# A change to a kernel

A Trainium2 kernel in raw Bass. Each change is traced through the code before it is run; then its result is given, and at the end why.

## The inputs

From the reference program:

~~~python
D_MODEL = 1024
BATCH = 1
SEQ = 512
DEPTH = 2
N_HEADS = 8
Q_LORA = 256
KV_LORA = 128
QK_NOPE = 64
QK_ROPE = 32
QK_DIM = QK_NOPE + QK_ROPE
V_DIM = 64
ATTN_WIDTH = N_HEADS * V_DIM
ROPE_THETA = 10000.0
Q_BLOCK = 128
D_SSM = 512
GROUP_CH = 16
N_GROUPS = D_SSM // GROUP_CH
STATE = 64
DT_MIN = 0.001
DT_MAX = 0.1
D_FF = ((8 * D_MODEL + 3 * 256 - 1) // (3 * 256)) * 256
IN_COLS = Q_LORA + KV_LORA + QK_ROPE + D_SSM + 2 * D_MODEL
EPS = 1e-6
kernel_name = "mla_s5_gated_hybrid_encoder"
_drawn_inputs = setup_inputs
def setup_inputs(seed: int = 0) -> dict:
    key = jax.random.key(seed)
    ks = jax.random.split(key, 32)
    def nrm(k, shape, fan_in):
        return jax.random.normal(k, shape, jnp.float32) * (fan_in ** -0.5)
    def gain(k, shape):
        return 1.0 + 0.02 * jax.random.normal(k, shape, jnp.float32)
    L = DEPTH
    n_idx = jnp.arange(STATE, dtype=jnp.float32)
    lam_re = -0.5 + 0.01 * jax.random.normal(ks[15], (L, 2, N_GROUPS, STATE), jnp.float32)
    lam_im = math.pi * n_idx + 0.01 * jax.random.normal(ks[16], (L, 2, N_GROUPS, STATE), jnp.float32)
    log_dt = jax.random.uniform(ks[17], (L, 2, N_GROUPS), jnp.float32,
                                minval=math.log(DT_MIN), maxval=math.log(DT_MAX))
    return {
        "x": jax.random.normal(ks[0], (BATCH, SEQ, D_MODEL), jnp.float32),
        "norm1_g": gain(ks[1], (L, D_MODEL)),
        "w_in": nrm(ks[2], (L, D_MODEL, IN_COLS), D_MODEL),
        "q_lat_g": gain(ks[3], (L, Q_LORA)),
        "w_uq": nrm(ks[4], (L, Q_LORA, N_HEADS * QK_DIM), Q_LORA),
        "kv_lat_g": gain(ks[5], (L, KV_LORA)),
        "w_uk": nrm(ks[6], (L, KV_LORA, N_HEADS * QK_NOPE), KV_LORA),
        "w_uv": nrm(ks[7], (L, KV_LORA, N_HEADS * V_DIM), KV_LORA),
        "q_norm_g": gain(ks[8], (L, QK_DIM)),
        "k_norm_g": gain(ks[9], (L, QK_DIM)),
        "w_attn_up": nrm(ks[10], (L, ATTN_WIDTH, D_MODEL), ATTN_WIDTH),
        "ssm_lam_re": lam_re,
        "ssm_lam_im": lam_im,
        "ssm_log_dt": log_dt,
        "ssm_b_re": nrm(ks[11], (L, 2, N_GROUPS, STATE, GROUP_CH), 2 * GROUP_CH),
        "ssm_b_im": nrm(ks[12], (L, 2, N_GROUPS, STATE, GROUP_CH), 2 * GROUP_CH),
        "ssm_c_re": nrm(ks[13], (L, 2, N_GROUPS, GROUP_CH, STATE), 2 * STATE),
        "ssm_c_im": nrm(ks[14], (L, 2, N_GROUPS, GROUP_CH, STATE), 2 * STATE),
        "ssm_d": jax.random.normal(ks[18], (L, D_SSM), jnp.float32),
        "w_glu": nrm(ks[19], (L, D_SSM, 2 * D_MODEL), D_SSM),
        "w_o": nrm(ks[20], (L, D_MODEL, D_MODEL), D_MODEL),
        "norm2_g": gain(ks[21], (L, D_MODEL)),
        "w_ffn_gate": nrm(ks[22], (L, D_MODEL, D_FF), D_MODEL),
        "w_ffn_up": nrm(ks[23], (L, D_MODEL, D_FF), D_MODEL),
        "w_ffn_down": nrm(ks[24], (L, D_FF, D_MODEL), D_FF),
    }
def setup_inputs(seed=0):
    import zlib
    import numpy as np
    out = dict(_drawn_inputs(seed))
    spreads = {}
    factors = {'norm1_g': 7.756,
     'q_lat_g': 8.0,
     'kv_lat_g': 8.0,
     'q_norm_g': 8.0,
     'k_norm_g': 8.0,
     'ssm_lam_re': 8.0,
     'ssm_b_re': 3.269,
     'ssm_b_im': 3.287,
     'ssm_c_re': 3.261,
     'ssm_c_im': 3.247,
     'norm2_g': 2.679}
    for name, (base, spread) in spreads.items():
        noise = np.random.default_rng([zlib.crc32(name.encode()), seed]).standard_normal(out[name].shape)
        drawn = base * np.exp(spread * noise) if base else spread * noise
        out[name] = jnp.asarray(drawn.astype(out[name].dtype))
    for name, factor in factors.items():
        out[name] = (out[name] * factor).astype(out[name].dtype)
    return out
~~~

## The kernel

This version passes the check below. Parts that the changes do not touch are left out, as marked.

~~~python
from contextlib import ExitStack
import numpy as np
import concourse.bass as bass
from concourse import mybir
ALU = mybir.AluOpType
ACT = mybir.ActivationFunctionType
AX = mybir.AxisListType
F32 = mybir.dt.float32
F32R = mybir.dt.float32r
P = 128
D_MODEL, SEQ, DEPTH = 1024, 512, 2
HEADS, QK, NOPE, ROPE, VD = 8, 96, 64, 32, 64
Q_LORA, KV_LORA = 256, 128
D_SSM, GCH, STATE = 512, 16, 64
D_FF = ((8 * D_MODEL + 3 * 256 - 1) // (3 * 256)) * 256
EPS = 1e-6
THETA = 10000.0
KT = D_MODEL // P
TT = SEQ // P
QC, LC = Q_LORA // P, (Q_LORA + KV_LORA) // P
LAT = Q_LORA + KV_LORA + ROPE
HALF = ROPE // 2
PAIRS = HEADS // 2
UNITS = 2 * TT
FB = D_FF // P
CHUNK = P // GCH
NCH = SEQ // CHUNK
BLOCKS = D_SSM // P
BG = P // GCH
PG = BG // 2
C8 = PG * 2
NPW = CHUNK + 1
KW = (2 * CHUNK - 1) * GCH
HC = D_MODEL // 2
S_U, S_LAT, S_GATE, S_ATT, S_UP, S_GLU, S_WO, S_FFN, S_DOWN = 0, 4, 8, 24, 28, 32, 40, 48, 92
SLABS = 116
RING = 4
STAGES = 2
AHEAD = 3
DOWN_SLABS = 12
C32 = BLOCKS * C8
PAR = 3 * C32 + 2 * C32 * GCH
DEEP = 3
QKV = 2 * (QK + NOPE + VD)
QKC = 2 * (QK + NOPE)
GCOLS = 2 * KT + LC
SM_SCALE = 1.0 / float(np.sqrt(QK))
MAGIC = 12582912.0
TWO_PI = 2 * np.pi
PI_A, PI_B = 6.28125, 0.00193500518798828125
PI_C = TWO_PI - PI_A - PI_B
PI_IN = 3.1415925
def build(nc, xT, stream, gcols, gqk, grows, dskip, params, cmat, rope, ident_in, out):
    with ExitStack() as ctx:
        def sem(name):
            return ctx.enter_context(nc.semaphore(name))
        def sb(name, shape, dt=F32):
            return ctx.enter_context(nc.sbuf_tensor(name, shape, dt))
        X = sb("X", [P, KT, SEQ])
# ... lines 60 to 71 left out
        SS = sb("SS", [P, SEQ])
        RS = sb("RS", [P, SEQ])
# ... lines 74 to 81 left out
        KD = sb("KD", [GCH, BG * GCH])
        KR = sb("KR", [P, TT, ROPE])
# ... lines 84 to 87 left out
        ARENA = 109 * 1024
        ctx.enter_context(nc.sbuf_tensor("arena", [P, ARENA // 4 + 8], F32))
        class Region:
            def __init__(self, at):
                self.at = at
            def take(self, name, shape, dt=F32):
                size = int(np.prod(shape[1:])) * 4
                size = (size + 31) // 32 * 32
                assert self.at + size <= ARENA, (name, self.at, size)
                t = nc.alloc_sbuf_tensor_at(name, shape, dt, offset=arena_at + self.at)
                self.at += size
                return t
        XGB = KT * SEQ * 4 * 2
# ... lines 101 to 113 left out
        LZ = r.take("LZ", [P, TT, LAT])
        U = r.take("U", [P, BG, NCH])
        Call = r.take("Call", [P, BLOCKS, 2, C8 * GCH])
        rot = r.take("rot", [P, 3, C32])
        pwc = r.take("pwc", [P, 2, C32, NPW])
        pwi = r.take("pwi", [P, 2, C32, CHUNK])
        BB = r.take("BB", [P, 2, C32, GCH])
        BBb = r.take("BBb", [P, 2, C8, GCH])
        tmpp = r.take("tmpp", [P, 2, C8 // 2, P])
        BPI = r.take("BPI", [P, 2, C8, P])
        work_at = r.at
        work = r.take("work", [P, 2, C8 * NPW * GCH])
        in_at = r.at
        InT = r.take("InT", [P, 2, C8, P])
        CP = r.take("CP", [P, 2, C8, NPW * GCH])
        TR = r.take("TR", [P, 2, C8, NCH])
        decay = r.take("decay", [P, C8, NCH])
        S = r.take("S", [P, 2, C8, NCH])
        Toep = r.take("Toep", [P, BG, P])
        Kf = Region(work_at).take("Kf", [GCH, BG, KW])
        r2 = Region(in_at)
        RV = r2.take("RV", [P, 2, C8 * NCH])
        RT = r2.take("RT", [P, 2, C8 * NCH])
# ... lines 137 to 142 left out
        uT = Region(r.at - BG * P * 4).take("uT", [P, CHUNK, NCH])
        r2 = Region(r.at - BG * P * 4 - C8 * NCH * 8 - C8 * NCH * 12)
        lsq = r2.take("lsq", [P, TT, LAT])
        ssm_end = r.at
# ... lines 147 to 151 left out
        QW = r.take("QW", [P, TT, 2, QK])
        KW_ = r.take("KW_", [P, TT, 2, QK])
# ... lines 154 to 177 left out
        u_scr = nc.dram_tensor("u_scr", [BLOCKS, CHUNK, P, NCH], F32).ap()
        y_scr = nc.dram_tensor("y_scr", [BLOCKS, P, SEQ], F32).ap()
        ps = ctx.enter_context(nc.psum_tensor("ps", [P, 8, SEQ], F32))
# ... lines 181 to 219 left out
        k_ready = sem("k_ready")
        toep_loaded = sem("toep_loaded")
        v_ps = sem("v_ps")
        s_ready = sem("s_ready")
        y_done = sem("y_done")
        y_copied = sem("y_copied")
        yt_ps = sem("yt_ps")
# ... lines 227 to 268 left out
        TURN = ((0, 0), (2, 1), (1, 6), (3, 7))
        block = ctx.enter_context(nc.Block())
        @block.sync
        def _(sp):
            for k in range(KT):
                sp.dma_start(X[:, k, :], xT[k]).then_inc(x_loaded, 16)
                if k < STAGES:
                    sp.dma_start(stage[:, k, :], stream[k]).then_inc(staged[k], 16)
            with sp.Fori(1, DEPTH * SLABS // STAGES) as i:
                for s in range(STAGES):
                    sp.wait_ge(wl_ready, STAGES * i + (s + 1 - STAGES))
# ... lines 280 to 285 left out
        def _(pool):
# ... lines 287 to 289 left out
            def remainder(n, s):
                pool.wait_ge(wh_ready, n + 1)
                pool.wait_ge(slab_done, n + 1)
                pool.tensor_tensor(wl[:, s, :], stage[:, s % STAGES, :], wh[:, s, :].bitcast(F32),
                                   ALU.subtract).then_inc(wl_ready, 1)
            with pool.Fori(0, DEPTH) as l:
                for n in range(S_GATE):
                    remainder(SLABS * l + n, n % RING)
                with pool.Fori(0, BLOCKS) as b:
                    for half in range(2):
                        if half == 0:
                            pool.wait_ge(pow_ready, l + 1)
                            pool.wait_ge(inT_ps, BLOCKS * l + b + 1)
                            pool.sem_inc(pool_entered, 1)
                        c0 = C8 // 2 * half
                        sh = [P, C8 // 2, CHUNK, GCH]
                        cols = bass.ds(C8 * b + c0, C8 // 2)
                        o = [BPI[:, r, c0:c0 + C8 // 2, :].rearrange("p c (s g) -> p c s g", g=GCH) for r in range(2)]
                        w = [pwi[:, r, cols, :][:, :, :, None].broadcast_to(sh) for r in range(2)]
                        a = [BB[:, r, cols, :][:, :, None, :].broadcast_to(sh) for r in range(2)]
                        t = [tmpp[:, r].rearrange("p c (s g) -> p c s g", g=GCH) for r in range(2)]
                        pool.tensor_tensor(o[0], a[0], w[0], ALU.mult)
# ... lines 312 to 322 left out
                def normed(n):
                    pool.wait_ge(qk_inv, n + 1)
                    pool.sem_inc(pool_entered, 1)
                    r2 = [ast[:, c, :].rearrange("p (t h) -> p t h", h=2) for c in range(2)]
                    pool.tensor_tensor(QW[:], qkv[:, :, 0:2 * QK].rearrange("p t (h q) -> p t h q", h=2),
                       r2[0][:, :, :, None].broadcast_to([P, TT, 2, QK]), ALU.mult)
                    pool.tensor_tensor(KW_[:, :, :, 0:NOPE], qkv[:, :, 2 * QK:QKC].rearrange("p t (h q) -> p t h q", h=2),
                       r2[1][:, :, :, None].broadcast_to([P, TT, 2, NOPE]), ALU.mult)
                    pool.tensor_tensor(KW_[:, :, :, NOPE:QK], KR[:, :, None, :].broadcast_to([P, TT, 2, ROPE]),
                       r2[1][:, :, :, None].broadcast_to([P, TT, 2, ROPE]), ALU.mult)
                    pool.drain()
                def rotated():
                    q1, q2 = QW[:, :, :, NOPE:NOPE + HALF], QW[:, :, :, NOPE + HALF:QK]
                    cs = [ctab[:, c, :, None, :].broadcast_to([P, TT, 2, HALF]) for c in range(4)]
                    for o, a, w in ((0, q1, cs[0]), (1, q2, cs[1]), (2, q2, cs[2]), (3, q1, cs[3])):
                        pool.tensor_tensor(rt[:, o], a, w, ALU.mult)
                    pool.drain()
                    pool.tensor_tensor(q1, rt[:, 0], rt[:, 1], ALU.subtract)
                    pool.tensor_tensor(q2, rt[:, 2], rt[:, 3], ALU.add)
                    pool.drain().then_inc(qk_ready, 1)
                def v_rest(n):
                    pool.wait_ge(vh_ready, n + 1)
                    pool.tensor_tensor(vl[:], qkv[:, :, QKC:QKV], vh[:].bitcast(F32), ALU.subtract).then_inc(v_ready, 1)
                normed(PAIRS * l)
                rotated()
                v_rest(PAIRS * l)
                with pool.Fori(0, PAIRS - 1) as hp:
                    normed(PAIRS * l + hp + 1)
                    rotated()
                    v_rest(PAIRS * l + hp + 1)
                with pool.Fori(0, (SLABS - S_UP) // RING) as i:
                    for s in range(RING):
                        remainder(SLABS * l + S_UP + RING * i + s, s)
        @block.scalar
        def _(act):
            def copy(o, i, **kw):
                return act.activation(o, i, ACT.Copy, **kw)
            def split(l, n, j):
                act.wait_ge(staged[j % STAGES], 16 * (SLABS // STAGES * l + 1) + 8 * (n - j % STAGES))
                act.wait_ge(slab_done, SLABS * l + n + 1)
                copy(wh[:, j, :], stage[:, j % STAGES, :]).then_inc(wh_ready, 1)
# ... lines 364 to 366 left out
            act.sem_inc(y_sent, 16)
            act.sem_inc(toep_loaded, 128)
            with act.Fori(0, DEPTH) as l:
                act.wait_ge(slab_done, RING + SLABS * l)
                act.dma_start(gcol[:], gcols[l]).then_inc(gain_loaded, 16)
# ... lines 372 to 420 left out
                act.wait_ge(u_sent, 64 * l + 64)
                with act.Fori(0, BLOCKS) as b:
                    act.dma_start(U[:].rearrange("p g k -> p (g k)"),
                                  u_scr[b].rearrange("s (c g) k -> (s c) (g k)", g=BG)).then_inc(u_loaded, 16)
# ... lines 425 to 430 left out
                    for j in range(4):
                        split(l, S_GATE + AHEAD + 4 * b + j, (AHEAD + j) % RING)
                        if j == 1:
# ... lines 434 to 440 left out
                            for s in range(CHUNK):
                                at = (CHUNK - 1 - s) * GCH
                                act.dma_start(Toep[s * GCH:(s + 1) * GCH, :, :], Kf[:, :, at:at + P])\
                                   .then_inc(toep_loaded, 16)
                        if j == 3:
                            act.wait_ge(y_done, BLOCKS * l + b + 2)
                            for gi in range(2):
                                last = copy(Yb[:].rearrange("k s (g c) -> k g s c", c=GCH)[:, gi::2, :, :],
# ... lines 449 to 462 left out
                def raw(n, t):
                    act.wait_ge(qkv_ps, TT * n + t + 1)
                    copy(qkv[:, t, :], ps[:, 6 + t % 2, 0:QKV]).then_inc(qkv_copied, 1)
                def squares(n):
                    act.wait_ge(qkv_copied, TT * n + TT)
                    act.activation(qks[:], qkv[:, :, 0:QKC], ACT.Square).then_inc(qk_sq, 1)
                def root(n):
                    act.wait_ge(qk_ss, n + 1)
                    act.activation(ast[:], ast[:], ACT.Sqrt, bias=eps[:], scale=1.0 / QK).then_inc(qk_rms, 1)
                def turned(n):
                    for i, (c, bank) in enumerate(TURN):
                        act.wait_ge(qkT_ps, 4 * n + i + 1)
                        copy(qkTh[:, c, :], ps[0:QK, bank, :], scale=gcol2[:, c // 2:c // 2 + 1]).then_inc(qkTh_ready, 1)
# ... lines 476 to 516 left out
                turned(PAIRS * l)
                with act.Fori(0, PAIRS - 1) as hp:
                    units(hp, False)
                units(PAIRS - 1, True)
                act.wait_ge(o_ready, PAIRS * l + PAIRS + 1)
                act.wait_ge(y_sent, 16 * (BLOCKS * l + BLOCKS + 1))
                act.dma_start(yT[:].rearrange("p b s k -> p b (s k)"),
                              y_scr.rearrange("b p n -> p b n")).then_inc(y_loaded, 16)
                for j in range(4):
# ... lines 526 to 530 left out
                    act.activation(gel[:, j % 2, :].rearrange("p (k s) -> p s k", s=CHUNK), yT[:, j, :, :],
                                   ACT.Gelu_apprx_tanh).then_inc(gelu_ready, 1)
                with act.Fori(0, KT // 4) as i:
                    for j in range(4):
                        m = 4 * i + j
# ... lines 536 to 538 left out
                        act.activation(sig[:, j % 2, :], ps[:, 5 + 2 * (j % 2), :], ACT.Sigmoid).then_inc(sig_ready, 1)
                with act.Fori(0, KT // 4) as i:
                    for j in range(4):
                        m = 4 * i + j
                        split(l, S_WO + AHEAD + m, (AHEAD + j) % RING)
                        act.wait_ge(xm_ready, KT * l + m + 5)
                        act.wait_ge(x2_ready, KT * l + m + 1)
                        copy(xg2h[:, m, :], X[:, m, :], scale=gcol[:, bass.ds(m + KT, 1)])
                        act.activation(sq[:, j % 2, :], X[:, m, :], ACT.Square).then_inc(x2h_ready, 1)
                act.wait_ge(stat_ready, 2 * l + 2)
                act.activation(RS[:], ps[:, 0, :], ACT.Sqrt, bias=eps[:], scale=1.0 / D_MODEL).then_inc(rms_ready, 1)
                with act.Fori(0, FB // 2) as i:
                    for j in range(4):
                        split(l, S_FFN + AHEAD + 4 * i + j, (AHEAD + j) % RING)
                        if j % 2:
# ... lines 554 to 557 left out
                            copy(hidh[:, 2 * i + b, :], hid[:, b, :]).then_inc(hidh_ready, 1)
                with act.Fori(0, 5) as i:
                    for j in range(4):
                        split(l, S_DOWN + AHEAD + 4 * i + j, (AHEAD + j) % RING)
                split(l, SLABS - 1, RING - 1)
        @block.vector
        def _(dve):
            tt, ts, stt, cp = dve.tensor_tensor, dve.tensor_scalar, dve.scalar_tensor_tensor, dve.tensor_copy
            MUL, ADD, SUB = ALU.mult, ALU.add, ALU.subtract
            def complex_product(o, a, b, t):
                tt(o[0], a[0], b[0], MUL)
                tt(o[1], a[0], b[1], MUL)
                tt(t[0], a[1], b[1], MUL)
                tt(t[1], a[1], b[0], MUL)
                dve.drain()
                tt(o[0], o[0], t[0], SUB)
                return tt(o[1], o[1], t[1], ADD)
            for s, n in ((gate_free, 2), (o_ready, 1), (up_free, 4), (mix_ready, 2), (xm_ready, 4), (x2_ready, 2), (ffn_free, 2)):
                dve.sem_inc(s, n)
            dve.wait_ge(x_loaded, 16 * KT)
            dve.sem_inc(x_ready, KT)
            with dve.Fori(0, DEPTH) as l:
                for k in range(KT):
                    dve.wait_ge(xh_ready, KT * l + k + 1)
                    stt(xgl[:, k, :], X[:, k, :], gcol[:, k:k + 1], xgh[:, k, :].bitcast(F32), MUL, SUB)
                    if k == 0:
                        cp(SS[:], sq[:, 0, :]).then_inc(xg_ready, 1)
                    else:
                        tt(SS[:], SS[:], sq[:, k % 2, :], ADD).then_inc(xg_ready, 1)
                    dve.drain()
                f = lambda i, n=1: small[:, i, :] if n == 1 else small[:, i:i + n, :]
                lre, lim = par[:, 0:C32], par[:, C32:2 * C32]
                Bv = par[:, 3 * C32:PAR].rearrange("p (r c g) -> p r c g", r=2, c=C32)
                dve.wait_ge(dt_ready, l + 1)
                tt(f(1), lre, f(0), MUL)
                tt(f(13), lim, f(0), MUL)
                dve.drain()
                ts(f(14), f(13), float(CHUNK), None, MUL)
                dve.drain()
                ts(f(15, 2), f(13, 2), 1.0 / TWO_PI, MAGIC, MUL, ADD)
                dve.drain()
                ts(f(15, 2), f(15, 2), MAGIC, None, SUB)
                dve.drain()
                for c in (PI_A, PI_B, PI_C):
                    stt(f(13, 2), f(15, 2), -c, f(13, 2), MUL, ADD)
                    dve.drain()
                ts(f(3, 2), f(13, 2), PI_IN, -PI_IN, ALU.min, ALU.max)
                dve.drain()
                ts(f(5, 2), f(3, 2), -1.0, None, MUL)
                dve.drain()
                tt(f(5, 2), f(5, 2), f(3, 2), ALU.min)
                dve.drain()
                ts(f(5, 2), f(5, 2), TWO_PI / 4, None, ADD).then_inc(ang_ready, 1)
                dve.wait_ge(rms_ready, 2 * l + 1)
                dve.reciprocal(RS[:], RS[:]).then_inc(rs_ready, 1)
                dve.drain()
                for j in range(4):
                    dve.wait_ge(slab_done, RING + SLABS * l + S_U + j + 1)
                    if j:
                        dve.wait_ge(u_sent, 64 * l + 16 * j)
                    tt(uT[:].rearrange("p s k -> p k s"), ps[:, j, :].rearrange("p (k s) -> p k s", s=CHUNK),
                       RS[:].rearrange("p (k s) -> p k s", s=CHUNK), MUL).then_inc(u_taken, 1)
                    if j == 1:
                        dve.wait_ge(rcol_ps, l + 1)
                        cp(rscol[:], ps[:, 5, 0::P]).then_inc(rcol_ready, 1)
                        dve.wait_ge(trig_ready, l + 1)
                        tt(f(17), f(7), f(11), MUL)
                        tt(f(18), f(7), f(9), MUL)
                        tt(f(20), lre, lre, MUL)
                        tt(f(21), lim, lim, MUL)
                        dve.drain()
                        ts(f(19), f(17), 1.0, None, SUB)
                        tt(f(20), f(20), f(21), ADD)
                        dve.drain()
                        dve.reciprocal(f(20), f(20))
                        tt(f(22), f(19), lre, MUL)
                        tt(f(23), f(18), lim, MUL)
                        tt(f(24), f(18), lre, MUL)
                        tt(f(25), f(19), lim, MUL)
                        dve.drain()
                        tt(f(22), f(22), f(23), ADD)
                        tt(f(24), f(24), f(25), SUB)
                        dve.memset(pwr[:, 0, :, 0], 1.0)
                        dve.memset(pwr[:, 1, :, 0], 0.0)
                        cp(pwr[:, :, :, 1], f(17, 2))
                        dve.drain()
                        tt(f(22), f(22), f(20), MUL)
                        tt(f(24), f(24), f(20), MUL)
                        for m in (1, 2, 4):
                            w = [pwr[:, r, :, m:m + 1].broadcast_to([P, C32, m]) for r in range(2)]
                            a = [pwr[:, r, :, 1:m + 1] for r in range(2)]
                            o = [pwr[:, r, :, m + 1:2 * m + 1] for r in range(2)]
                            t = [work[:, r, 0:C32 * m].rearrange("p (c m) -> p c m", m=m) for r in range(2)]
                            complex_product(o, a, w, t)
                            dve.drain()
                        w = [f(22 + 2 * r)[:, :, None].broadcast_to([P, C32, GCH]) for r in range(2)]
                        t = [work[:, r, 0:C32 * GCH].rearrange("p (c g) -> p c g", g=GCH) for r in range(2)]
                        complex_product([BB[:, 0], BB[:, 1]], [Bv[:, 0], Bv[:, 1]], w, t)
                        for r in range(2):
                            cp(pwi[:, r, 0::2, :], pwr[:, r, 0::2, CHUNK - 1::-1])
                            cp(pwi[:, r, 1::2, :], pwr[:, r, 1::2, 0:CHUNK])
                            cp(pwc[:, r, 0::2, :], pwr[:, r, 0::2, :])
                            last = cp(pwc[:, r, 1::2, :], pwr[:, r, 1::2, ::-1])
                        dve.drain().then_inc(pow_ready, 1)
                dve.wait_ge(lat_rms, l + 1)
                dve.reciprocal(lst[:], lst[:])
                kr = LZ[:, :, LC * P:LAT]
                tt(kr, kr, grow[:, 1:2, :].broadcast_to([P, TT, ROPE]), MUL)
                dve.drain()
                for t in range(TT):
                    ts(LZ[:, t, 0:Q_LORA], LZ[:, t, 0:Q_LORA], lst[:, 0, t:t + 1], None, MUL)
                    ts(LZ[:, t, Q_LORA:LC * P], LZ[:, t, Q_LORA:LC * P], lst[:, 1, t:t + 1], None, MUL)
                k1_, k2_ = LZ[:, :, LC * P:LC * P + HALF], LZ[:, :, LC * P + HALF:LAT]
                cos, sin = csb[:, 0, :, :], csb[:, 1, :, :]
                for o, a, b in ((0, k1_, cos), (1, k2_, sin), (2, k2_, cos), (3, k1_, sin)):
                    tt(krt[:, o, :, :], a, b, MUL)
                dve.drain()
                tt(KR[:, :, 0:HALF], krt[:, 0, :, :], krt[:, 1, :, :], SUB)
                tt(KR[:, :, HALF:ROPE], krt[:, 2, :, :], krt[:, 3, :, :], ADD)
                for o, trig, g in ((0, cos, 0), (1, sin, 1), (2, cos, 1), (3, sin, 0)):
                    tt(ctab[:, o, :, :], trig, grow[:, 0:1, g * HALF:(g + 1) * HALF].broadcast_to([P, TT, HALF]), MUL)
                dve.drain().then_inc(latn_ready, 1)
                def gate(b, j):
                    dve.wait_ge(slab_done, RING + SLABS * l + S_GATE + 4 * b + (j + 1))
                    tt(gates[:, 4 * b + j, :], ps[:, j % 2, :], RS[:], MUL).then_inc(gate_free, 1)
                with dve.Fori(0, BLOCKS) as b:
                    cols = bass.ds(C8 * b, C8)
                    cp(TR[:, 0, :, 0], rot[:, 2, cols])
                    cp(TR[:, 1, :, 0], rot[:, 1, cols])
                    cp(decay[:], rot[:, 0, cols][:, :, None].broadcast_to([P, C8, NCH]))
                    dve.drain()
                    dve.memset(decay[:, :, 0], 0.0)
                    m = 1
                    while m < NCH:
                        w = [TR[:, r, :, m - 1:m].broadcast_to([P, C8, m]) for r in range(2)]
                        a = [TR[:, r, :, 0:m] for r in range(2)]
                        o = [TR[:, r, :, m:2 * m] for r in range(2)]
                        t = [work[:, r, 0:C8 * m].rearrange("p (c m) -> p c m", m=m) for r in range(2)]
                        if m == 1:
                            dve.wait_ge(toep_loaded, 128 * (BLOCKS * l + b + 1))
                        complex_product(o, a, w, t)
                        dve.drain()
                        m *= 2
                    sh = [P, C8, NPW, GCH]
                    o = [CP[:, r].rearrange("p c (s g) -> p c s g", g=GCH) for r in range(2)]
                    w = [pwc[:, r, cols, :][:, :, :, None].broadcast_to(sh) for r in range(2)]
                    a = [Call[:, bass.ds(b, 1), r, :].rearrange("p o (c g) -> p (o c) g", g=GCH)[:, :, None, :]
                         .broadcast_to(sh) for r in range(2)]
                    t = [work[:, r, :].rearrange("p (c s g) -> p c s g", s=NPW, g=GCH) for r in range(2)]
                    tt(t[0], a[1], w[1], MUL)
                    tt(t[1], a[1], w[0], MUL)
                    dve.wait_ge(y_done, BLOCKS * l + b + 1)
                    tt(o[0], a[0], w[0], MUL)
                    tt(o[1], a[0], w[1], MUL)
                    cp(BBb[:], BB[:, :, cols, :])
                    dve.drain()
                    c0, c1 = (CP[:, r].rearrange("p c q -> p (c q)") for r in range(2))
                    tt(c0, c0, work[:, 0, :], SUB)
                    stt(c1, c1, -1.0, work[:, 1, :], MUL, SUB).then_inc(cp_ready, 1)
                    gate(b, 0)
                    dve.drain()
                    dve.wait_ge(v_ps, BLOCKS * l + b + 1)
                    T0, T1 = (TR[:, r].rearrange("p c k -> p (c k)") for r in range(2))
                    tt(RV[:, 0, :], ps[:, 2, :], T0, MUL)
                    tt(RV[:, 1, :], ps[:, 3, :], T0, MUL)
                    tt(RT[:, 0, :], ps[:, 3, :], T1, MUL)
                    tt(RT[:, 1, :], ps[:, 2, :], T1, MUL)
                    dve.drain()
                    tt(RV[:, 0, :], RV[:, 0, :], RT[:, 0, :], ADD)
                    tt(RV[:, 1, :], RV[:, 1, :], RT[:, 1, :], SUB)
                    dve.drain()
                    dec = decay[:].rearrange("p c k -> p (c k)")
                    for r in range(2):
                        dve.tensor_tensor_scan(RT[:, r, :], dec, RV[:, r, :], 0.0, MUL, ADD)
                    dve.memset(S[:, :, 0::2, 0], 0.0)
                    dve.memset(S[:, :, 1::2, NCH - 1], 0.0)
                    dve.drain()
                    tt(RV[:, 0, :], RT[:, 0, :], T0, MUL)
                    tt(RV[:, 1, :], RT[:, 1, :], T0, MUL)
                    dve.drain()
                    tt(RT[:, 0, :], RT[:, 0, :], T1, MUL)
                    tt(RT[:, 1, :], RT[:, 1, :], T1, MUL)
                    dve.drain()
                    for r, op in ((0, SUB), (1, ADD)):
                        a, b_ = (w.rearrange("p (c k) -> p c k", k=NCH) for w in (RV[:, r, :], RT[:, 1 - r, :]))
                        tt(S[:, r, 0::2, 1:NCH], a[:, 0::2, 0:NCH - 1], b_[:, 0::2, 0:NCH - 1], op)
                        last = tt(S[:, r, 1::2, 0:NCH - 1], a[:, 1::2, NCH - 2::-1], b_[:, 1::2, NCH - 2::-1], op)
                    last.then_inc(s_ready, 1)
                    dve.wait_ge(k_copied, BLOCKS * l + b + 1)
                    mid = (CHUNK - 1) * GCH
                    kd = KD[:].rearrange("p (g c) -> p g c", c=GCH)
                    tt(kd, ident[0:GCH, None, 0:GCH].broadcast_to([GCH, BG, GCH]),
                       dsk[:, bass.ds(BG * (BLOCKS * l + b), BG)][:, :, None].broadcast_to([GCH, BG, GCH]), MUL)
                    for gi in range(2):
                        kv = ps[0:GCH, 4 + 2 * gi:6 + 2 * gi, :].rearrange("p b (h c) -> p (b h) c", h=2)
                        tt(Kf[:, gi::2, mid:P], Kf[:, gi::2, mid:P], kv[:, :, 0:GCH], ADD)
                    dve.drain()
                    tt(Kf[:, :, mid:P], Kf[:, :, mid:P], kd, ADD).then_inc(k_ready, 1)
                    gate(b, 1)
                    gate(b, 2)
                    gate(b, 3)
                    dve.drain()
                dve.wait_ge(latTh_ready, l + 1)
                for c in range(LC):
                    last = stt(latTl[:, c, :], ps[:, 5 + c, :], gcol[:, 2 * KT + c:2 * KT + c + 1],
                               latTh[:, c, :].bitcast(F32), MUL, SUB)
                last.then_inc(latT_ready, 1)
                def sums(n):
                    dve.wait_ge(qk_sq, n + 1)
                    dve.tensor_reduce(ast[:, 0, :], qks[:, :, 0:2 * QK].rearrange("p t (h q) -> p t h q", h=2),
                                      AX.X, ADD)
                    dve.tensor_reduce(ast[:, 1, :], qks[:, :, 2 * QK:QKC].rearrange("p t (h q) -> p t h q", h=2),
                                      AX.X, ADD)
                    dve.drain()
                    k2 = ast[:, 1, :].rearrange("p (t h) -> p t h", h=2)
                    tt(k2, k2, kss[:, :, None].broadcast_to([P, TT, 2]), ADD).then_inc(qk_ss, 1)
                def inverse(n):
                    dve.wait_ge(qk_rms, n + 1)
                    dve.reciprocal(ast[:], ast[:]).then_inc(qk_inv, 1)
                def turned(n):
                    for i, (c, bank) in enumerate(TURN):
                        dve.wait_ge(qkTh_ready, 4 * n + (i + 1))
                        stt(qkTl[:, c, :], ps[0:QK, bank, :], gcol2[:, c // 2:c // 2 + 1],
                            qkTh[:, c, :].bitcast(F32), MUL, SUB).then_inc(qkT_ready, 1)
                def output(hp):
                    dve.wait_ge(oh_ready, PAIRS * l + hp + 1)
                    tt(oTl[0:VD, hp, :], ps[0:VD, 4, :], oTh[0:VD, hp, :].bitcast(F32), SUB)
                    tt(oTl[VD:P, hp, :], ps[VD:P, 5, :], oTh[VD:P, hp, :].bitcast(F32), SUB).then_inc(o_ready, 1)
                def units(hp, first=False, last=False):
                    n = PAIRS * l + hp
                    for u in range(UNITS + 2):
                        at = UNITS * n + u
                        if u < UNITS:
                            e = u % DEEP
                            dve.wait_ge(score_ps, at + 1)
                            dve.reduce_max(mxs[:, e:e + 1], ps[:, u % 2, :], AX.X)
                            dve.drain()
                            ts(nmx[:, e:e + 1], mxs[:, e:e + 1], -SM_SCALE, None, MUL).then_inc(max_ready, 1)
                        if 1 <= u <= UNITS:
                            e = (u - 1) % DEEP
                            dve.wait_ge(exp_ready, at)
                            dve.reciprocal(prc[:, e:e + 1], psm[:, e:e + 1])
                            dve.drain()
                            ts(prob[:, e, :], prob[:, e, :], prc[:, e:e + 1], None, MUL).then_inc(prob_ready, 1)
                        if u == 1 and not first:
                            output(hp - 1)
                        if u >= 2:
                            v = u - 2
                            o = (slice(None), v // 2 % 2, slice(None), slice(v % 2 * P, (v % 2 + 1) * P))
                            dve.wait_ge(pTh_ready, at - 1)
                            tt(pTl[o], ps[:, 2 + v % 2, :].rearrange("p (t q) -> p t q", q=P),
                               pTh[o].bitcast(F32), SUB).then_inc(pT_ready, 1)
                        if not last:
                            if u == 1 + TT:
                                sums(n + 1)
                            if u == 2 + TT:
                                inverse(n + 1)
                    if not last:
                        turned(n + 1)
                sums(PAIRS * l)
                inverse(PAIRS * l)
                turned(PAIRS * l)
                units(0, first=True)
                with dve.Fori(1, PAIRS - 1) as hp:
                    units(hp)
                units(PAIRS - 1, last=True)
                output(PAIRS - 1)
                dve.wait_ge(gate_done, 2 * KT * l + 2 * KT)
                for j in range(4):
                    dve.wait_ge(slab_done, RING + SLABS * l + S_UP + j + 1)
                    for c in range(2):
                        m = 2 * j + c
                        tt(gates[:, m, :], gates[:, m, :], ps[:, 2 * (j % 2) + c, :], MUL).then_inc(up_free, 1)
                    dve.wait_ge(gelu_ready, BLOCKS * l + j + 1)
                    cp(gyh[:, j, :], gel[:, j % 2, :])
                    dve.drain()
                    tt(gyl[:, j, :], gel[:, j % 2, :], gyh[:, j, :].bitcast(F32), SUB).then_inc(gy_ready, 1)
                with dve.Fori(0, KT // 4) as i:
                    for j in range(4):
                        m = 4 * i + j
                        mx = mix[:, j % 2, :]
                        dve.drain()
                        dve.wait_ge(sig_ready, KT * l + m + 1)
                        tt(mx, ps[:, 4 + 2 * (j % 2), :], sig[:, j % 2, :], MUL)
                        dve.drain()
                        tt(mx, mx, gates[:, KT + m, :], MUL)
                        dve.drain()
                        tt(mx, mx, gates[:, m, :], ADD)
                        dve.drain()
                        cp(mixh[:, m, :], mx)
                        dve.drain()
                        tt(mixl[:, m, :], mx, mixh[:, m, :].bitcast(F32), SUB).then_inc(mix_ready, 1)
                dve.memset(SS[:], 0.0)
                with dve.Fori(0, KT // 4) as i:
                    for j in range(4):
                        m = 4 * i + j
                        dve.wait_ge(slab_done, RING + SLABS * l + S_WO + 1 + m)
                        tt(X[:, m, :], X[:, m, :], ps[:, j, :], ADD).then_inc(xm_ready, 1)
                        dve.drain()
                        dve.wait_ge(x2h_ready, KT * l + m + 1)
                        stt(xg2l[:, m, :], X[:, m, :], gcol[:, bass.ds(m + KT, 1)], xg2h[:, m, :].bitcast(F32), MUL, SUB)
                        tt(SS[:], SS[:], sq[:, j % 2, :], ADD).then_inc(x2_ready, 1)
                dve.wait_ge(rms_ready, 2 * l + 2)
                dve.reciprocal(RS[:], RS[:]).then_inc(rs_ready, 1)
                dve.drain()
                with dve.Fori(0, FB // 2) as i:
                    for b in range(2):
                        at = FB * l + 2 * i + (b + 1)
                        dve.wait_ge(slab_done, RING + SLABS * l + S_FFN + 4 * i + (2 * b + 1))
                        tt(act1[:, b, :], ps[:, 4 + 2 * b, :], RS[:], MUL).then_inc(gn_ready, 1)
                        dve.wait_ge(slab_done, RING + SLABS * l + S_FFN + 4 * i + (2 * b + 2))
                        tt(act2[:], ps[:, 5 + 2 * b, :], RS[:], MUL).then_inc(ffn_free, 1)
                        dve.drain()
                        dve.wait_ge(silu_ready, at)
                        tt(hid[:, b, :], act1[:, b, :], act2[:], MUL).then_inc(hid_ready, 1)
                        dve.drain()
                        dve.wait_ge(hidh_ready, at)
                        tt(hidl[:, 2 * i + b, :], hid[:, b, :], hidh[:, 2 * i + b, :].bitcast(F32), SUB)\
                            .then_inc(hidl_ready, 1)
                for h in range(2):
                    dve.wait_ge(slab_done, RING + SLABS * l + S_DOWN + DOWN_SLABS * (h + 1))
                    for c in range(KT // 2):
                        m = KT // 2 * h + c
# ... lines 881 to 883 left out
        def _(pe):
            def products(o, wt, x, start, stop):
                pe.matmul(o, wt[0], x[0], start=start, stop=False)
                pe.matmul(o, wt[0], x[1], start=False, stop=False)
                return pe.matmul(o, wt[1], x[0], start=False, stop=stop)
            def weight(s, a, n):
                return wh[:, s, a:a + n], wl[:, s, a:a + n]
            def enter():
                pe.sem_inc(entered, 1)
            pe.sem_inc(slab_done, RING)
            pe.sem_inc(y_done, 1)
            pe.sem_inc(inT_ps, 1)
            pe.wait_ge(const_loaded, 48)
            pe.wait_ge(const_set, 1)
            with pe.Fori(0, DEPTH) as l:
                def ready(n):
                    pe.wait_ge(wl_ready, SLABS * l + n + 1)
                for j in range(4):
# ... lines 902 to 908 left out
                    if j == 0:
                        pe.matmul(ps[:, 4, :], ones[:], SS[:], start=True, stop=True).then_inc(stat_ready, 1)
                    if j == 1:
                        pe.wait_ge(rs_ready, 2 * l + 1)
# ... lines 913 to 927 left out
                enter()
                with pe.Fori(0, BLOCKS) as b:
                    nb = BLOCKS * l + b + 1
                    def gate(j):
                        ready(S_GATE + 4 * b + j)
                        pe.wait_ge(gate_free, 2 * KT * l + 4 * b + (j + 1))
                        for k in range(KT):
                            last = products(ps[:, j % 2, :], weight(j, k * P, P), (xgh[:, k, :], xgl[:, k, :]),
                                            k == 0, k == KT - 1)
                        last.then_inc(slab_done, 1)
                    pe.wait_ge(bpi_ready, 2 * nb)
                    for r in range(2):
                        for c in range(C8):
                            last = pe.transpose(ps[:, 4 + 2 * r + c // 4, (c % 4) * P:(c % 4 + 1) * P],
                                                BPI[:, r, c, :], ident[:])
# ... lines 943 to 947 left out
                    for q in range(PG):
                        for gi in range(2):
                            for d in range(2):
                                c = 2 * q + d
                                rhs = U[:, 2 * q + gi, ::-1] if d else U[:, 2 * q + gi, :]
                                for r in range(2):
                                    last = pe.matmul(ps[gi * STATE:(gi + 1) * STATE, 2 + r, c * NCH:(c + 1) * NCH],
                                                     InT[:, r, c, gi * STATE:(gi + 1) * STATE], rhs,
                                                     start=True, stop=True)
                    last.then_inc(v_ps, 1)
                    pe.wait_ge(cp_ready, nb)
# ... lines 959 to 970 left out
                    gate(2)
                    pe.wait_ge(toep_loaded, 128 * (nb + 1))
                    pe.wait_ge(s_ready, nb)
                    enter()
                    for gi in range(2):
                        h = slice(gi * STATE, (gi + 1) * STATE)
                        for q in range(PG):
                            o = ps[0:NCH, 2 + gi, q * P:(q + 1) * P]
                            pe.matmul(o, U[:, 2 * q + gi, :], Toep[:, 2 * q + gi, :], start=True, stop=False)
                            for d in range(2):
                                c = 2 * q + d
                                at = (1 - d) * GCH
                                for r in range(2):
                                    last = pe.matmul(o, S[h, r, c, :], CP[h, r, c, at:at + P], start=False,
                                                     stop=(d == 1 and r == 1))
                    last.then_inc(y_done, 1)
                    gate(3)
                    pe.wait_ge(y_copied, nb)
# ... lines 989 to 1002 left out
                def qkv_tile(hp, t):
# ... lines 1004 to 1014 left out
                    last = products(o[:, 2 * QK:QKV], (latTh[:, QC, tok], latTl[:, QC, tok]),
                                    [w[:, 4 * QK:4 * QK + 2 * P] for w in wp], True, True)
                    last.then_inc(qkv_ps, 1)
                def turn(n):
                    pe.wait_ge(qk_ready, n + 1)
                    pe.sem_inc(slab_done, 1)
                    for c, bank in TURN:
                        for t in range(TT):
                            last = pe.transpose(ps[0:QK, bank, t * P:(t + 1) * P], (QW, KW_)[c // 2][:, t, c % 2, :],
                                                ident[:])
                        last.then_inc(qkT_ps, 1)
                def units(hp, last_pair):
                    n = PAIRS * l + hp
                    for u in range(UNITS + 3):
                        at = UNITS * n + u
                        if u < UNITS:
# ... lines 1031 to 1035 left out
                            products(ps[:, u % 2, :], (qkTh[:, h, tok], qkTl[:, h, tok]),
                                     (qkTh[:, 2 + h, :], qkTl[:, 2 + h, :]), True, True).then_inc(score_ps, 1)
                        if not last_pair and 1 <= u <= TT:
                            if u == 1:
# ... lines 1040 to 1066 left out
                turn(PAIRS * l)
                with pe.Fori(0, PAIRS - 1) as hp:
                    units(hp, False)
                units(PAIRS - 1, True)
                pe.wait_ge(o_ready, PAIRS * l + PAIRS + 1)
                for j in range(4):
# ... lines 1073 to 1080 left out
                enter()
                with pe.Fori(0, KT // 4) as i:
                    for j in range(4):
                        ready(S_GLU + 4 * i + j)
# ... lines 1085 to 1091 left out
                enter()
                with pe.Fori(0, KT // 4) as i:
                    for j in range(4):
                        ready(S_WO + 4 * i + j)
# ... lines 1096 to 1100 left out
                pe.wait_ge(x2_ready, KT * l + KT + 2)
                pe.matmul(ps[:, 0, :], ones[:], SS[:], start=True, stop=True).then_inc(stat_ready, 1)
                with pe.Fori(0, FB // 2) as i:
                    for j in range(4):
                        ready(S_FFN + 4 * i + j)
# ... lines 1106 to 1125 left out
def lay_out(x, norm1_g, w_in, q_lat_g, w_uq, kv_lat_g, w_uk, w_uv, q_norm_g, k_norm_g,
            w_attn_up, ssm_lam_re, ssm_lam_im, ssm_log_dt, ssm_b_re, ssm_b_im, ssm_c_re,
            ssm_c_im, ssm_d, w_glu, w_o, norm2_g, w_ffn_gate, w_ffn_up, w_ffn_down):
    L = DEPTH
    def cols(w, n):
        _, k, m = w.shape
        return w.reshape(L, k // P, P, m // n, n).transpose(0, 3, 2, 1, 4)
    stream = np.zeros((L, SLABS, P, 1024), np.float32)
    def put(at, n, parts, col=0):
        parts = parts.reshape(L, n, P, -1)
        stream[:, at:at + n, :, col:col + parts.shape[-1]] = parts
    w_u = w_in[:, :, LAT:LAT + D_SSM].reshape(L, D_MODEL, BLOCKS, BG, GCH).transpose(0, 1, 2, 4, 3)
    put(S_U, 4, cols(w_u.reshape(L, D_MODEL, D_SSM), P))
    put(S_LAT, 4, w_in[:, :, :LAT].reshape(L, 4, 2, P, LAT).transpose(0, 1, 3, 2, 4))
    put(S_GATE, 2 * KT, cols(w_in[:, :, LAT + D_SSM:], P))
    put(S_ATT, PAIRS, cols(w_uq, 2 * QK))
    put(S_ATT, PAIRS, cols(w_uk, P), 4 * QK)
    put(S_ATT, PAIRS, cols(w_uv, P), 4 * QK + P)
    put(S_UP, 4, cols(w_attn_up, 2 * P))
    glu = np.concatenate([cols(w_glu[:, :, :D_MODEL], P), cols(w_glu[:, :, D_MODEL:], P)], -1)
    put(S_GLU, KT, glu)
    put(S_WO, KT, cols(w_o, P))
    put(S_FFN, 2 * FB, np.stack([cols(w_ffn_gate, P), cols(w_ffn_up, P)], 2))
    down = w_ffn_down.reshape(L, FB, P, 2, HC).transpose(0, 3, 2, 1, 4)
    for h in range(2):
# ... lines 1151 to 1154 left out
    def column(g):
        return g.reshape(L, -1, P).transpose(0, 2, 1)
# ... lines 1157 to 1161 left out
    def state(a):
        a = a.reshape((L, 2, BLOCKS, PG, 2, STATE, -1))
        return a.transpose(0, 4, 5, 2, 3, 1, 6).reshape(L, P, BLOCKS, -1)
# ... lines 1165 to 1176 left out
def kernel(**inputs):
    import concourse.bacc as bacc
    from concourse.bass_utils import run_bass_kernel_spmd
    data = lay_out(**{k: np.asarray(v) for k, v in inputs.items()})
    nc = bacc.Bacc("TRN2", target_bir_lowering=False, num_devices=1)
    arrays, args = {}, []
    for name, a in data.items():
        a = np.ascontiguousarray(a)
        arrays[f"in_{name}"] = a
        args.append(nc.dram_tensor(f"in_{name}", a.shape, mybir.dt.from_np(a.dtype), kind="ExternalInput").ap())
    args.append(nc.dram_tensor("out_x", (KT, P, SEQ), F32, kind="ExternalOutput").ap())
# ... lines 1188 to 1191 left out
~~~

## The check

Each version is built for the chip and then run in the instruction-level simulator with its race detector on. The run must end, and the outputs must be finite and agree with the reference within bounds. A version can fail by a data race, a semaphore race, a deadlock, NaN or inf, wrong values, a read of memory that it has not written, or a refusal by the build. The simulator fills memory that was never written with NaN and refuses most reads of bytes that still belong to an earlier tile.

## Change 1, to the kernel above

~~~diff
--- before.py
+++ after.py
@@ -680,7 +680,7 @@
                 def gate(b, j):
                     dve.wait_ge(slab_done, RING + SLABS * l + S_GATE + 4 * b + (j + 1))
                     tt(gates[:, 4 * b + j, :], ps[:, j % 2, :], RS[:], MUL).then_inc(gate_free, 1)
-                with dve.Fori(0, BLOCKS) as b:
+                def turns(b, tmp):
                     cols = bass.ds(C8 * b, C8)
                     cp(TR[:, 0, :, 0], rot[:, 2, cols])
                     cp(TR[:, 1, :, 0], rot[:, 1, cols])
@@ -692,12 +692,13 @@
                         w = [TR[:, r, :, m - 1:m].broadcast_to([P, C8, m]) for r in range(2)]
                         a = [TR[:, r, :, 0:m] for r in range(2)]
                         o = [TR[:, r, :, m:2 * m] for r in range(2)]
-                        t = [work[:, r, 0:C8 * m].rearrange("p (c m) -> p c m", m=m) for r in range(2)]
-                        if m == 1:
-                            dve.wait_ge(toep_loaded, 128 * (BLOCKS * l + b + 1))
+                        t = [tmp[:, r, 0:C8 * m].rearrange("p (c m) -> p c m", m=m) for r in range(2)]
                         complex_product(o, a, w, t)
                         dve.drain()
                         m *= 2
+                def matrices(b):
+                    cols = bass.ds(C8 * b, C8)
+                    dve.wait_ge(toep_loaded, 128 * (BLOCKS * l + b + 1))
                     sh = [P, C8, NPW, GCH]
                     o = [CP[:, r].rearrange("p c (s g) -> p c s g", g=GCH) for r in range(2)]
                     w = [pwc[:, r, cols, :][:, :, :, None].broadcast_to(sh) for r in range(2)]
@@ -714,6 +715,7 @@
                     c0, c1 = (CP[:, r].rearrange("p c q -> p (c q)") for r in range(2))
                     tt(c0, c0, work[:, 0, :], SUB)
                     stt(c1, c1, -1.0, work[:, 1, :], MUL, SUB).then_inc(cp_ready, 1)
+                def s5(b, more):
                     gate(b, 0)
                     dve.drain()
                     dve.wait_ge(v_ps, BLOCKS * l + b + 1)
@@ -753,10 +755,19 @@
                         tt(Kf[:, gi::2, mid:P], Kf[:, gi::2, mid:P], kv[:, :, 0:GCH], ADD)
                     dve.drain()
                     tt(Kf[:, :, mid:P], Kf[:, :, mid:P], kd, ADD).then_inc(k_ready, 1)
+                    if more:
+                        turns(b + 1, RT)
                     gate(b, 1)
                     gate(b, 2)
+                    if more:
+                        matrices(b + 1)
                     gate(b, 3)
                     dve.drain()
+                turns(0, work)
+                matrices(0)
+                with dve.Fori(0, BLOCKS - 1) as b:
+                    s5(b, True)
+                s5(BLOCKS - 1, False)
                 dve.wait_ge(latTh_ready, l + 1)
                 for c in range(LC):
                     last = stt(latTl[:, c, :], ps[:, 5 + c, :], gcol[:, 2 * KT + c:2 * KT + c + 1],
~~~

### Trace

1. The diff, hunk by hunk.
   - Hunk 1: the head of the `Fori` body becomes `turns(b, tmp)`, which writes TR and decay and reads rot.
   - Hunk 2: the scratch `work` becomes `tmp`, and the `toep_loaded` wait at `m == 1` goes. A new `matrices(b)` opens with that wait; it covers CP, BBb, work, `y_done` and `cp_ready`.
   - Hunk 3: the rest becomes `s5(b, more)`, from `gate(b, 0)` on.
   - Hunk 4: after `k_ready`, `turns(b + 1, RT)` is added. `matrices(b + 1)` is added between `gate(b, 2)` and `gate(b, 3)`. Block 0 is prepared before the loop, the loop runs three trips, and `s5(3, False)` follows.

2. Shapes. BG = 8, PG = 4, C8 = 8, NCH = 64. RT is `[P, 2, C8 * NCH]`, 512 floats per half. The loop takes m = 1, 2, 4, 8, 16, 32, so `tmp[:, r, 0:C8 * m]` reaches 256 floats. In `work` a half holds 8*9*16 = 1152 floats. Both fit. The new operands are fp32 in SBUF on the Vector engine, as RT and TR already are in the RV and RT products. No space is added.

3. Names and indices. `turns(0, work)` and `matrices(0)` use `bass.ds(0, 8)` and `bass.ds(0, 1)`, a static start. `s5(3, False)` uses `gates[:, 12 + j, :]`. With a loop value, `C8 * (b + 1)` covers blocks 1 to 3 for b = 0, 1, 2. T0, T1, `dec`, `mid` and `kd` are set inside `s5`; `c0`, `c1` and `sh` inside `matrices`. The tuple `a, b_` does not rebind `b`, so `turns(b + 1, RT)` gets the right block. Nothing is read before it is set.

4. Does `turns(b + 1, RT)` overwrite values still being read? TR, T1 and decay are last read by the RV/RT products and the scan, with drains behind them. RT and RV are last read by the `S` additions, which carry `s_ready`. After these come the `kd` product, the two `Kf` additions and `dve.drain()`; only `tt(Kf[:, :, mid:P], ..., kd, ADD)` follows that drain before `turns`. All old reads of TR, decay and RT are therefore complete, and the Kf addition touches none of them.

5. Are the hazards inside `turns` closed? The two `TR` columns and `decay` are written, then drained, then `decay[:, :, 0]` is zeroed. `complex_product` writes o and t, drains, and reads both; a drain follows each pass. At m = 1 it reads TR column 0 and writes column 1; at m = 32 it reads 0 to 31 and writes 32 to 63. Each t range is written before it is read. The last drain leaves nothing pending.

6. RT is not private. `r2 = Region(in_at)` places RV and RT where `InT` starts: RV is 2*512*4 = 4096 bytes, RT the next 4096, and InT is 2*8*128*4 = 8192. So RT is the second half of InT. Can InT for block b + 1 be filled while `turns(b + 1, RT)` still writes? The filling lines are left out, but its data must come from the transposes of BPI for block b + 1, which PE issues at the top of its next trip, after `gate(3)` of block b.

   PE `gate(3)` waits `gate_free` at 16l + 4b + 4. The semaphore starts at 2 and each layer adds 16, so 4b + 2 gates of this layer must be done: `gate(b, 0)` and `gate(b, 1)`. With b = 0 the value 4 needs two gates; with b = 2 the value 12 needs ten. `gate(b, 1)` on the Vector engine follows `turns` and its final drain. The chain is RT writes, drain, `gate_free`, PE `gate(3)`, transposes, InT fill. It orders them.

   In the other direction, InT of block b is read by the V matmuls, and `dve.wait_ge(v_ps, ...)` precedes all of `turns(b + 1)`. That closes too.

7. `work` and Kf share `work_at`. Kf is 8*240*4 = 7680 bytes, inside work's 9216. The removed wait kept the block's scratch off Kf while the Toep copies read it. During `turns(b + 1)` the Toep copies of block b may well be in flight, but the scratch there is RT. The first write to `work` is `tt(t[0], a[1], w[1], MUL)` in `matrices(b + 1)`, behind `toep_loaded` at 128*(4l + b + 2). The initial 128 plus 128 per block makes this exactly block b's eight copies of 16. The Trainium skill's DMA page says the full increment means that all data has landed, and this count needs all eight in full, with no later copies yet issued.

8. `turns(0, work)` has lost its wait. For l = 0 no copy has run and the old wait was met by 128. For l = 1 the copies of layer 0, block 3 read Kf. PE waited `toep_loaded` at 128*5 before that block's y matmuls, then ran `gate(3)`; the Vector engine's `gate(3, 3)` waited on that `slab_done`. The copies were thus complete before layer 1 began on this engine. Closed.

9. CP and BBb are written earlier than before. `dve.wait_ge(y_done, BLOCKS * l + (b + 1) + 1)` needs the initial 1 plus b + 1 blocks, so y of block b is finished, and the y matmuls come after PE's use of cp_ready for that block. The S writes of `s5(b + 1)` come behind that same wait. The reads of `work` by `c0` and `c1` follow a drain. The next Kf contents depend on K products after `cp_ready` of b + 1, as before.

10. Could the early waits close a cycle? `matrices(b + 1)` sits before `gate(b, 3)`. Y of block b needs PE `gate(2)` (4b + 3 - 2 = 4b + 1 gates, so only `gate(b, 0)`), `s_ready` and `toep_loaded`. The Toep copies need `k_ready`, given before `turns`, and ACT's j = 1 split, which needs only slab `gate(0)`. ACT's j = 3 split needs `gate(2)` on PE, not `gate(b, 3)`. After y, PE `gate(3)` needs `gate(b, 1)`, already done, so `gate(b, 3)` is then served. For b = 3 nothing is added. PE lines 959 to 970 are partly left out, but no printed wait depends on `gate(b, 3)` before y.

11. Semaphore counts. `cp_ready` still rises once per block: one before the loop, three in it. It reaches 4l + b + 2 only after y of block b, when PE has passed its wait at 4l + b + 1. The order of gates per block is unchanged, so `gate_free` and the banks `j % 2` keep their pairing. Neither `turns` nor `matrices` touches PSUM.

12. Weighing. No fault was found. The riskiest new access is RT as scratch, since RT lies over InT; it is closed by `pe.wait_ge(gate_free, 2 * KT * l + 4 * b + (j + 1))` for j = 3, together with `v_ps`. The second is `work` over Kf, closed by the `toep_loaded` wait at the head of `matrices`. The forecast is a pass; the remaining doubt lies in the left-out lines.

Verdict before the run: it passes the check (chance of passing: 88 in 100).

### Result

The version passed the check.

## Why change 1 passed

A near version failed with a data race:

~~~text
RaceCondition: Single-core race (core 0)
WRITE(RT_76) without proper synchronization with prior op READ(InT_68) which is PE instruction #239, but this WRITE is only synchronized with PE instructions through #197.
Prior Instruction I-3266 :  PE Matmult out=[dt.float32@ps_set+1536:[[4096, 64], [1, 64]]] in=[dt.float32@U_58_set:[[512, 128], [1, 64]], dt.float32@InT_68_set+1024:[[2048, 128], [1, 64]]] start_tensor_calc=True stop_tensor_calc=True tile_size=(128, 64) tile_position=(0, 0) 
[cut]
~~~

From that version to this one:

~~~diff
--- before.py
+++ after.py
@@ -681,5 +681,5 @@
                     dve.wait_ge(slab_done, RING + SLABS * l + S_GATE + 4 * b + (j + 1))
                     tt(gates[:, 4 * b + j, :], ps[:, j % 2, :], RS[:], MUL).then_inc(gate_free, 1)
-                def turns(b):
+                def turns(b, tmp):
                     cols = bass.ds(C8 * b, C8)
                     cp(TR[:, 0, :, 0], rot[:, 2, cols])
@@ -693,5 +693,5 @@
                         a = [TR[:, r, :, 0:m] for r in range(2)]
                         o = [TR[:, r, :, m:2 * m] for r in range(2)]
-                        t = [RT[:, r, 0:C8 * m].rearrange("p (c m) -> p c m", m=m) for r in range(2)]
+                        t = [tmp[:, r, 0:C8 * m].rearrange("p (c m) -> p c m", m=m) for r in range(2)]
                         complex_product(o, a, w, t)
                         dve.drain()
@@ -757,5 +757,5 @@
                     tt(Kf[:, :, mid:P], Kf[:, :, mid:P], kd, ADD).then_inc(k_ready, 1)
                     if more:
-                        turns(b + 1)
+                        turns(b + 1, RT)
                     gate(b, 1)
                     gate(b, 2)
@@ -764,6 +764,5 @@
                     gate(b, 3)
                     dve.drain()
-                dve.wait_ge(y_done, BLOCKS * l + 1)
-                turns(0)
+                turns(0, work)
                 matrices(0)
                 with dve.Fori(0, BLOCKS - 1) as b:
~~~

RT sits in `InT`'s bytes: `r2 = Region(in_at)` places RV (4096 bytes) and then RT over the second half of the 8192-byte `InT`.

The near version used RT for `turns(0)` too. Its wait, `dve.wait_ge(y_done, BLOCKS * l + 1)`, is met by PE's initial increment for l = 0 and by the previous layer's last block for l = 1. It says nothing about this layer's block-0 V matmuls, which read `InT`.

The message names that pair. The matmul reads `InT_68_set+1024`: 1024 floats is 4096 bytes, where RT begins. It writes `ps_set+1536`, bank 3, the r = 1 product.

Here `turns(0, work)` uses scratch that ends at `in_at`, so no V matmul reads it. `turns(b + 1, RT)` stays safe because `dve.wait_ge(v_ps, BLOCKS * l + b + 1)` precedes it. The refill of `InT` likely waits too: PE's `gate(3)` needs 4b + 2 gates, and `gate(b, 1)` follows the drained scratch. The fill lines are left out.

The deciding rule comes from the code and the message: an access to aliased bytes must be ordered against the other engine's use of that same block, either after it, as by `v_ps` here, or before it, as by `gate_free`.

The trace in hindsight. The forecast was right. Step 6 decided it, by finding RT inside `InT` and ordering it by `v_ps` before and `gate_free` after. Step 8 covered the removed wait for `turns(0, work)`, but the trace never said that `work` ends at `in_at`, the fact that separates this version from the near one. Step 6 rested on the left-out lines that fill `InT`, and step 10 partly on left-out PE lines. In the simulator the pass settles both doubts; it shows nothing about the chip.

To carry over. When a hoisted first trip reuses scratch that aliases another engine's operand, check that a wait on that engine's reads of the same block precedes it, or that the fill and those reads wait for it; a wait that holds inside the loop may have no counterpart before the loop.
